# A change to a kernel

A Trainium2 kernel in Tile. Each change is traced through the code before it is run; then its result is given, and at the end why.

## The inputs

From the reference program:

~~~python
D_MODEL = 2048
BATCH = 1
SEQ = 512
DEPTH = 1
CHUNK = 64
PLE_DIM = 256
EPS = 1e-6
A_HEADS = 8
A_HEAD_DIM = 128
A_WIDTH = A_HEADS * A_HEAD_DIM
IDX_HEADS = 16
IDX_DIM = 64
TOPK_MAX = 256
R_HEADS = 8
R_KEY_DIM = 128
R_VAL_DIM = 128
R_WIDTH = R_HEADS * R_VAL_DIM
ROPE_BASE = 10000.0
N_BUCKETS = 32
MAX_DISTANCE = 128
SPLITS = (A_WIDTH, A_WIDTH, A_WIDTH, A_WIDTH,
          IDX_HEADS * IDX_DIM, IDX_DIM, IDX_HEADS,
          R_HEADS * R_KEY_DIM, R_HEADS * R_KEY_DIM,
          R_WIDTH, R_WIDTH,
          D_MODEL, D_MODEL)
IN_WIDTH = int(sum(SPLITS))
SPLIT_POINTS = tuple(int(s) for s in np.cumsum(SPLITS)[:-1])
kernel_name = 'hybrid_dsa_retention_gated_block'
_drawn_inputs = setup_inputs
def setup_inputs(seed: int = 0) -> dict:
    key = jax.random.key(seed)
    ks = jax.random.split(key, 14)
    f32 = jnp.float32
    x = jax.random.normal(ks[0], (BATCH, SEQ, D_MODEL), f32)
    p = jax.random.normal(ks[1], (DEPTH, BATCH, SEQ, PLE_DIM), f32)
    offsets = jax.random.randint(ks[2], (BATCH, 1), 0, 64) * CHUNK
    positions = (offsets + jnp.arange(SEQ)[None, :]).astype(jnp.int32)
    w_in = jax.random.normal(ks[3], (DEPTH, D_MODEL, IN_WIDTH), f32) * D_MODEL ** -0.5
    norm_gain = 1.0 + 0.02 * jax.random.normal(ks[4], (DEPTH, D_MODEL), f32)
    w_a_out = jax.random.normal(ks[5], (DEPTH, A_WIDTH, D_MODEL), f32) * A_WIDTH ** -0.5
    w_b_out = jax.random.normal(ks[6], (DEPTH, R_WIDTH, D_MODEL), f32) * R_WIDTH ** -0.5
    w_o = jax.random.normal(ks[7], (DEPTH, D_MODEL, D_MODEL), f32) * D_MODEL ** -0.5
    ret_gn_gain = 1.0 + 0.02 * jax.random.normal(ks[8], (DEPTH, R_WIDTH), f32)
    w_ple = jax.random.normal(ks[9], (DEPTH, PLE_DIM, D_MODEL), f32) * PLE_DIM ** -0.5
    w_ple_gate = jax.random.normal(ks[10], (DEPTH, D_MODEL, D_MODEL), f32) * D_MODEL ** -0.5
    rel_bias = 0.5 * jax.random.normal(ks[11], (N_BUCKETS, A_HEADS), f32)
    final_gain = 1.0 + 0.02 * jax.random.normal(ks[12], (D_MODEL,), f32)
    return {'x': x, 'p': p, 'positions': positions, 'w_in': w_in, 'norm_gain': norm_gain,
            'w_a_out': w_a_out, 'w_b_out': w_b_out, 'w_o': w_o, 'ret_gn_gain': ret_gn_gain,
            'w_ple': w_ple, 'w_ple_gate': w_ple_gate, 'rel_bias': rel_bias,
            'final_gain': final_gain}
def setup_inputs(seed=0):
    import zlib
    import numpy as np
    out = dict(_drawn_inputs(seed))
    spreads = {}
    factors = {'norm_gain': 4.383, 'ret_gn_gain': 8.0, 'rel_bias': 3.247, 'final_gain': 2.908}
    for name, (base, spread) in spreads.items():
        noise = np.random.default_rng([zlib.crc32(name.encode()), seed]).standard_normal(out[name].shape)
        drawn = base * np.exp(spread * noise) if base else spread * noise
        out[name] = __import__('jax').numpy.asarray(drawn.astype(out[name].dtype))
    for name, factor in factors.items():
        out[name] = (out[name] * factor).astype(out[name].dtype)
    return out
~~~

## The kernel

This version passes the check below. Parts that the changes do not touch are left out, as marked.

~~~python
import collections
import contextlib
import heapq
import math
import concourse.bass as bass
import concourse.tile as tile
from concourse import mybir
F32 = mybir.dt.float32
F32R = mybir.dt.float32r
BF = mybir.dt.bfloat16
F16 = mybir.dt.float16
I32 = mybir.dt.int32
AF = mybir.ActivationFunctionType
OP = mybir.AluOpType
L = 512
D = 2048
KT = D // 128
NH = 8
NT = L // 128
EPS = 1e-6
NEG = -1e30
TOFF = [0, 128, 384, 768]
JOFF = [0, 512, 1024]
IOFF = [0, 0, 256, 640]
TWO_PI_INV = 1.0 / (2.0 * math.pi)
ROUND = 12582912.0
PI_A, PI_B = 6.25, 0.03125
PI_C = 0.00193500518798828125
PI_D = 2.0 * math.pi - PI_A - PI_B - PI_C
PI_CLAMP = 3.1415925
def block_kernel(tc, xT, pT, posb, posq, w_in, w_v, w_ik, w_a, w_b, w_o, w_ple, w_gate,
                 w_gt, w_pt, fgb, tab, gains, cst, dec, out, out_a, out_b):
    nc = tc.nc
    pe, dve, act, pool, sp = nc.tensor, nc.vector, nc.scalar, nc.gpsimd, nc.sync
    with contextlib.ExitStack() as ctx:
        cp = ctx.enter_context(tc.tile_pool(name="consts", bufs=1))
        up = ctx.enter_context(tc.tile_pool(name="slots", bufs=U_BUFS))
        bp = ctx.enter_context(tc.tile_pool(name="big", bufs=BIG_BUFS))
        wp = ctx.enter_context(tc.tile_pool(name="weights", bufs=W_BUFS))
        sm = ctx.enter_context(tc.tile_pool(name="small", bufs=8))
        pp = ctx.enter_context(tc.tile_pool(name="psum", bufs=8, space=bass.MemoryType.PSUM))
        dp = ctx.enter_context(tc.tile_pool(name="dram", bufs=1, space=bass.MemoryType.DRAM))
        if MANUAL:
            ctx.enter_context(tc.manual_schedule())
        def U(name, dt=F32):
            return up.tile([128, L], dt, name=name, tag="u")
        def B(name, dt=F32):
            return bp.tile([128, 1280], dt, name=name, tag="b")
        def P(name):
            return pp.tile([128, L], F32, name=name, tag="p")
        def S(name, n):
            return sm.tile([128, n], F32, name=name, tag=f"s{n}")
        def tok(t):
            return slice(128 * t, 128 * t + 128)
        raws = []
        units = []
# ... lines 57 to 59 left out
        state = {"raw": 0, "split": 0, "rate": BG_RATE}
        in_raws = set()
        def raw(src, k0, nk, cols, plus=None):
            raws.append((src, k0, nk, cols, plus))
            return len(raws) - 1
        def block(src, chunks, cols=128):
            ids, k0 = [], 0
            for nk in chunks:
                ids.append(len(units))
                units.append((raw(src, k0, nk, cols), None, nk, cols))
                k0 += nk
            return ids
        def block_pair(s1, s2):
            b11, b12, b21, b22 = (s1, 0), (s2, 0), (s1, 8), (s2, 8)
            first = len(units)
            t = raw(*b12, 8, 128, b22)
            w11, w21, w22 = (raw(*b, 8, 128) for b in (b11, b21, b22))
            for r, plus in ((t, b11), (w11, b12), (w21, None), (w22, None), (t, w21), (t, None), (w11, None)):
                units.append((r, plus, 8, 128))
            return list(range(first, first + 7))
        def view(t, nk, cols):
            return t.rearrange("p a c -> p (a c)")[:, 0:nk * cols].rearrange("p (a c) -> p a c", c=cols)
        def add_block(r, b):
            src, k0 = b
            pool.dma_start(out=raw_tiles[r], in_=src[:, k0:k0 + 8, :], accum_op=OP.add)
        def load_to(n):
            need = max((u[0] for u in units[:n]), default=-1) + 1
            while state["raw"] < need:
# ... lines 88 to 91 left out
                else:
                    t = wp.tile([128, 8, 128], F32, name="wraw", tag="wraw", bufs=RAW_BUFS)
                sp.dma_start(view(t, nk, cols), src[:, k0:k0 + nk, :])
                raw_tiles[i] = t
                if plus is not None:
                    add_block(i, plus)
                state["raw"] += 1
        def split_to(n):
            while state["split"] < min(n, len(units)):
                i = state["split"]
                load_to(i + 1)
                r, plus, nk, cols = units[i]
# ... lines 104 to 106 left out
                if i in in_raws:
                    t = wp.tile([128, 2, 512], F32R, name="whl", tag="wraw", bufs=RAW_BUFS)
                    h, l = t[:, 0:1], t[:, 1:2]
                elif nk * cols == L:
                    h, l = (U(n, F32R).rearrange("p (a c) -> p a c", c=cols) for n in ("wh4", "wl4"))
                else:
                    h, l = (view(wp.tile([128, 8, 128], F32R, name=n, tag=n), nk, cols) for n in ("wh", "wl"))
                act.activation(h, raw, AF.Copy)
                def rest(r=r, plus=plus, l=l, raw=raw, h=h):
                    if unfinished.pop(r, None) is None:
                        return
                    dve.tensor_sub(l, raw, h.bitcast(F32))
                    if isinstance(plus, int):
                        dve.tensor_add(raw, raw, view(raw_tiles[plus], nk, cols))
                    elif plus is not None:
                        add_block(r, plus)
                unfinished[r] = rest
                later(1, rest)
                loaded[i] = (h, l)
                state["split"] += 1
        todo = collections.deque()
        bg = collections.deque()
        soon = []
        tick = [0, 0]
        def later(n, f):
            if n <= 0:
                return f()
            tick[1] += 1
            heapq.heappush(soon, (tick[0] + n, tick[1], f))
        def step():
            tick[0] += 1
            while soon and soon[0][0] <= tick[0]:
                heapq.heappop(soon)[2]()
            f = todo.popleft() if todo else None
            if f is not None:
                f()
            elif bg and tick[0] % state["rate"] == 0:
                bg.popleft()()
        def drain():
            while todo or soon:
                step()
        def ksteps(ids):
            return [(i, k) for i in ids for k in range(units[i][2])]
        def gemms(jobs, ahead=None, order=None, each=None):
            pss = [P(j[4]) for j in jobs]
            seqs = [ksteps(j[0]) for j in jobs]
            late = order is not None
            order = order or range(len(seqs[0]))
            for s in order:
                for ps, seq, (_, w, parts, c, _) in zip(pss, seqs, jobs):
                    i, k = seq[s]
                    if k == 0:
                        split_to(i + (ahead or AHEAD) - (late and s > 0))
                        load_to(i + AHEAD + LOADS)
                    h, l = loaded[i]
                    a, b = parts[s][0][:, c], parts[s][1][:, c]
                    o = ps[:w.stop - w.start, c]
                    pe.matmul(o, h[:, k, w], a, start=(s == order[0]), stop=False)
                    pe.matmul(o, h[:, k, w], b, start=False, stop=False)
                    pe.matmul(o, l[:, k, w], a, start=False, stop=(s == order[-1]))
                    step()
                if each is not None:
                    each(s)
            return pss
        ALL = slice(0, L)
        def gemm(ids, parts, name, c=ALL, order=None):
            return gemms([(ids, slice(0, 128), parts, c, name)], order=order)[0]
        LO, HI = slice(0, 256), slice(256, 512)
        PRODUCTS = ("s3", "a11", "a12", "s4", "s2", "a22", "s1")
        def gemm_pair(ids, X, done, late=False):
            p, v, q, r = (P("ps_" + n) for n in ("p", "v", "q", "r"))
            E = {}
            def copy(n, src):
                E[n] = U(n)
                act.activation(E[n], src, AF.Copy)
            def out(f, x, y, i, c):
                t = U("e_t")
                f(t, x, y)
                done(t[:, LO], t[:, HI], i, c)
            def last():
                copy("e3", p)
                out(dve.tensor_sub, p, E["pv"], 1, HI)
                out(dve.tensor_add, r, E["e3"], 1, LO)
# ... lines 190 to 218 left out
        def combos(lo, hi, name, keep=None):
            X = {n: [None] * 8 for n in PRODUCTS}
            T = {}
            def parts(n, k, src, sign=1.0):
                t = U(name + n, F32R)
                act.activation(t[:, LO], src, AF.Copy, scale=sign)
                if sign > 0:
                    dve.tensor_sub(t[:, HI], src, t[:, LO].bitcast(F32))
                else:
                    dve.scalar_tensor_tensor(t[:, HI], src, sign, t[:, LO].bitcast(F32), op0=OP.mult, op1=OP.subtract)
                if keep is None:
                    X[n][k] = t
                else:
                    later(6, lambda: sp.dma_start(keep(n, k), t.bitcast(F32)))
            def sums(k):
                x, y = lo(k), hi(k)
                t1, t2 = T[k] = U("t1"), U("t2")
                dve.tensor_sub(t2[:, LO], x[:, LO], x[:, HI])
                dve.tensor_sub(t1[:, LO], x[:, HI], y[:, HI])
                dve.tensor_sub(t1[:, HI], x[:, LO], t1[:, LO])
                dve.tensor_sub(t2[:, HI], y[:, LO], t1[:, HI])
# ... lines 240 to 253 left out
        X_STEPS = 4
        K8 = (8, 8)
        col = lambda g, m: w_in[g + m]
        AQ, AK, AZ, IQ, RQ, RK, RZ, GA, GB = 0, 8, 16, 24, 32, 40, 48, 56, 72
# ... lines 258 to 270 left out
        PAIRED = [m + 8 * i for m in range(8) for i in range(2)]
# ... lines 272 to 277 left out
        g_sb = cp.tile([128, 40], F32, name="g_sb")
# ... lines 279 to 292 left out
        cs = cp.tile([128, 130], F32, name="cs")
        ident, invf, halfpi = cs[:, 0:128], cs[:, 128:129], cs[:, 129:130]
        pos_i = U("pos_i", I32)
        posq_i = cp.tile([128, 128], I32, name="posq_i")
        tb = cp.tile([128, 65], F32, name="tb")
        ones = cp.tile([128, 128], F32, name="ones")
        dve.memset(ones, 1.0)
        mhalf = cp.tile([128, 16], F32, name="mhalf")
# ... lines 301 to 303 left out
        def rms_acc(src, k, c=ALL):
            sq = U("sq")
            act.activation(sq[:, c], src, AF.Square)
            i = k % 2
            if acc[i] is None:
                acc[i] = sq
            else:
                (pool, dve)[i].tensor_add(acc[i][:, c], acc[i][:, c], sq[:, c])
        warm = U("warm", BF)
        dve.memset(warm, 0.0)
        wact = cp.tile([128, 16], F32, name="wact")
# ... lines 315 to 318 left out
        def x_split(k):
            h = U("hh", F32R)
            l = U("hl", F32R)
            act.activation(h, xs[k], AF.Copy, scale=ng[:, k:k + 1])
            dve.scalar_tensor_tensor(l, xs[k], ng[:, k:k + 1], h.bitcast(F32), op0=OP.mult, op1=OP.subtract)
            hparts.append((h, l))
        def rstd_nat(name, ts=range(NT)):
            ps = P("ps_ms")
            for t in ts:
                pe.matmul(ps[:, t:t + 1], acc[0][:, tok(t)], ones[:, 0:1], start=True, stop=True)
            r = cp.tile([128, NT], F32, name=name)
            c = slice(ts[0], ts[-1] + 1)
            dve.tensor_scalar(r[:, c], ps[:, c], 1.0 / D, EPS, op0=OP.mult, op1=OP.add)
            pool.tensor_tensor(r[:, c], r[:, c], mhalf[:, c], op=OP.pow)
            return r
        def bcast(r, name, ts=range(NT)):
            ps = P("ps_bc")
            for t in ts:
                pe.matmul(ps[:, tok(t)], r[:, t:t + 1].to_broadcast([128, 128]), ident, start=True, stop=True)
            o = U(name)
            c = slice(128 * ts[0], 128 * ts[-1] + 128)
            act.activation(o[:, c], ps[:, c], AF.Copy)
            return o, ps
# ... lines 342 to 359 left out
        def iq_split(ps):
            ta = U("ta", F32R)
            tz = U("tz", F32R)
            act.activation(ta[0:64, 128:], ps[0:64, 128:], AF.Copy)
            act.activation(tz[64:128, 128:], ps[64:128, 128:], AF.Copy)
            dve.tensor_sub(ta[64:128, 128:], ps[0:64, 128:], ta[0:64, 128:].bitcast(F32))
            dve.tensor_sub(tz[0:64, 128:], ps[64:128, 128:], tz[64:128, 128:].bitcast(F32))
            return ta, tz
        R = {}
# ... lines 369 to 371 left out
        def f_sum():
            dve.tensor_add(acc[0], acc[0], acc[1])
        def f_rnat():
            R["nat"] = rstd_nat("r_nat")
            acc[0] = acc[1] = None
            r2w = cp.tile([128, NT], F32, name="r2w")
            dve.tensor_mul(r2w, R["nat"], R["nat"])
            dve.tensor_scalar(r2w, r2w, 2.0 ** -5, None, op0=OP.mult)
            R["r2w"] = r2w
        wq = cp.tile([128, NT, 16], F32, name="wq")
# ... lines 382 to 399 left out
        def f_keys2():
            kn, kmv, krs = R["k"]
            kd = U("kd")
            for t in range(NT):
                c = slice(128 * t, 128 * t + 64)
                for s in range(2):
                    dve.tensor_scalar(kd[:, 128 * t + 64 * s:128 * t + 64 * s + 64], kn[:, c],
                                      kmv[:, 2 * t:2 * t + 1], krs[:, t:t + 1], op0=OP.subtract, op1=OP.mult)
            R["kd"] = kd
        def f_keys3():
            ps = P("ps_kT")
            for t in range(NT):
                pe.transpose(ps[:, tok(t)], R["kd"][:, tok(t)], ident)
            ikh = U("ikh", F32R)
            ikl = U("ikl", F32R)
            act.activation(ikh, ps, AF.Copy)
            dve.tensor_sub(ikl, ps, ikh.bitcast(F32))
            R["ik"] = ikh, ikl
        relf = U("relf")
        thr = cp.tile([128, 128], F32, name="thr")
        d2 = cp.tile([128, 2, 32], F16, name="d2")
        d_back = cp.tile([128, 1], F32, name="d_back")
        def f_bcast():
            R["b"] = bcast(R["nat"], "r_b")[0]
        def f_pos():
# ... lines 425 to 430 left out
            dl = R["dl"] = cp.tile([128, 32], F32, name="dl")
# ... lines 432 to 436 left out
        def f_table1():
            R["pd"] = P("ps_d")
            pe.matmul(R["pd"][:, 0:128], R["d8"][:, 0:1].to_broadcast([128, 128]), ident, start=True, stop=True)
        def f_table2():
            d8, dl = R["d8"], R["dl"]
            dve.max(d8, R["pd"][:, 0:128])
            e = cp.tile([128, 1], F32, name="d_exp")
            dve.tensor_scalar(e.bitcast(I32), d8[:, 0:1].bitcast(I32), 0x7F800000, None, op0=OP.bitwise_and)
            dve.tensor_scalar(e, e, 2.0 ** -100, None, op0=OP.max)
            up_to = cp.tile([128, 1], F32, name="d_up")
# ... lines 447 to 452 left out
        def f_rope1():
            ang = U("ang")
            dve.tensor_copy(ang, pos_i)
            dve.tensor_scalar(ang, ang, invf, None, op0=OP.mult)
            kk = U("kk")
            dve.tensor_scalar(kk, ang, TWO_PI_INV, ROUND, op0=OP.mult, op1=OP.add)
            dve.tensor_scalar(kk, kk, ROUND, None, op0=OP.subtract)
            R["ang"], R["kk"] = ang, kk
        def f_turns(i):
            ang = R["ang"]
            for c in (PI_A, PI_B, PI_C, PI_D)[2 * i:2 * i + 2]:
                dve.scalar_tensor_tensor(ang, R["kk"], -c, ang, op0=OP.mult, op1=OP.add)
            if i:
                dve.tensor_scalar(ang, ang, PI_CLAMP, -PI_CLAMP, op0=OP.min, op1=OP.max)
        def f_rope2():
            ang = R["ang"]
            st = U("st")
            act.activation(st, ang, AF.Sin)
            dve.scalar_tensor_tensor(ang, ang, -1.0, ang, op0=OP.mult, op1=OP.max)
            ct = U("ct")
            act.activation(ct, ang, AF.Sin, scale=-1.0, bias=halfpi)
            dve.tensor_scalar(st[0:64, :], st[0:64, :], -1.0, None, op0=OP.mult)
            R["ct"], R["st"] = ct, st
# ... lines 476 to 500 left out
        def index_tile(m, ix):
            if m > 1:
                todo.extend(N3)
            for s in range(2):
                for t in range(1, NT):
                    todo.append(lambda s=s, t=t: index_score(2 * m + s, ix[s], t))
# ... lines 507 to 511 left out
        mneg = cp.tile([128, 1280], BF, name="mneg")
        def f_masks():
            for t in range(1, NT):
                o = IOFF[t] + 128 * t + 64
                dve.memset(R["isc"][0:64, o:o + 64], -3.2e38)
            dve.memset(mneg[:, 0:128], 0.0)
            dve.memset(mneg[0:64, 64:128], NEG)
        todo.append(f_masks)
        state["rate"] = BG_RATES[0]
        def topk_round(t, last):
            a = R["isc"][:, IOFF[t]:IOFF[t] + 128 * (t + 1)]
            m8 = S("m8", 8)
            dve.max(m8, a)
            dve.match_replace(out=a, in_to_replace=m8, in_values=a, imm_value=-3.39e38)
            if last:
                dve.tensor_scalar(mneg[:, TOFF[t]:TOFF[t] + 128 * (t + 1)], a, -3.3e38, NEG,
                                  op0=OP.is_gt, op1=OP.mult)
        scr = dp.tile([NH, 128, 1280], F32, name="scr")
        bias_e = {}
        def bias_mask(b, i):
            t, gs = b
            ln = 128 * (t + 1)
            if i == 0:
                bias_e[b] = bp.tile([128, 2560], F16, name="mk", tag="b")
            q = 4 * gs[i // 4] + i % 4
            dve.tensor_scalar(bias_e[b][:, ln * i:ln * i + ln], relf[:, :ln], thr[:, q:q + 1], None, op0=OP.is_ge)
        def bias_mm(b):
            t, gs = b
            ln = 128 * (t + 1)
            mk = bias_e.pop(b)
            ps = P("ps_bias")
            for n in range(len(gs)):
                for i in range(2):
                    for j in range(4):
                        m = 4 * n + j
                        pe.matmul(ps[32 * j:32 * j + 32, ln * n:ln * n + ln], d2[:, i, :], mk[:, ln * m:ln * m + ln],
                                  start=(i == 0), stop=(i == 1), tile_position=(0, 32 * j))
            return ps
        def bias_out(b, ps):
            t, gs = b
            ln = 128 * (t + 1)
            e = U("bev")
            act.activation(e[:, :ln * len(gs)], ps[:, :ln * len(gs)], AF.Copy, scale=d_back)
            for n, g in enumerate(gs):
                dst = bass.AP(tensor=scr.tensor, offset=scr.offset + 16 * (g % 8) * 1280 + TOFF[t],
                              ap=[[1280, 16], [128 * 1280, NH], [1, ln]])
                later(8 + 4 * n, lambda dst=dst, n=n: sp.dma_start(dst, e[:, ln * n:ln * n + ln]))
        def bias_banks(banks):
            for b, ps in [(b, bias_mm(b)) for b in banks]:
                bias_out(b, ps)
        hd = dp.tile([56, 128, L], F32, name="hd")
        x_at = {(n, k): hd[8 * i + k] for i, n in enumerate(PRODUCTS) for k in range(8)}
        xn = {}
        def xn_load(k):
            for i in (k, k + 8):
                xn[i] = U("xn")
                sp.dma_start(xn[i], xT[:, i, :])
        def xn_norm(k):
            for i in (k, k + 8):
                dve.scalar_tensor_tensor(xn[i], xn[i], ng[:, i:i + 1], R["b"], op0=OP.mult, op1=OP.mult)
        _, h_step = combos(lambda k: xn[k], lambda k: xn[k + 8], "h", lambda n, k: x_at[n, k])
        bg.append(lambda: xn_load(0))
        for k in range(8):
            if k < 7:
                bg.append(lambda k=k: xn_load(k + 1))
            bg.append(lambda k=k: xn_norm(k))
            bg.extend([lambda k=k, i=i: h_step(k, i) for i in range(X_STEPS)])
        bg.append(lambda: state.update(rate=BG_RATES[1]))
        for r in range(16):
            for t in range(1, NT):
                bg.append(lambda r=r, t=t: topk_round(t, r == 15))
        banks = [(t, tuple(range(8 * t + g, 8 * t + g + n))) for t, n in reversed(tuple(enumerate((4, 2, 1, 1))))
                 for g in range(0, 8, n)]
        for n in range(0, len(banks), 2):
            two = banks[n:n + 2]
            bg.extend([lambda b=b, i=i: bias_mask(b, i) for b in two for i in range(4 * len(b[1]))])
            bg.append(lambda two=two: later(6, lambda: bias_banks(two)))
        def split(src, name, lag=0):
            h = U(name + "h", F32R)
            l = U(name + "l", F32R)
            later(lag, lambda: act.activation(h, src, AF.Copy))
            later(lag and lag + 1, lambda: dve.tensor_sub(l, src, h.bitcast(F32)))
            return h, l
        def three(o, lhs, rhs, cl, cr):
            pe.matmul(o, lhs[0][:, cl], rhs[0][:, cr], start=True, stop=False)
            pe.matmul(o, lhs[0][:, cl], rhs[1][:, cr], start=False, stop=False)
            pe.matmul(o, lhs[1][:, cl], rhs[0][:, cr], start=False, stop=True)
        def values(ids, name, each=lambda s: None):
            pss = [P("ps_vn") for _ in range(NT)]
            seq = ksteps(ids)
            for s, (i, k) in enumerate(seq):
                if k == 0:
                    split_to(i + AHEAD)
                    load_to(i + AHEAD + LOADS)
                h, l = loaded[i]
                a, b = hparts[s]
                for t in range(NT):
                    pe.matmul(pss[t], a[:, tok(t)], h[:, k], start=(s == 0), stop=False)
                    pe.matmul(pss[t], a[:, tok(t)], l[:, k], start=False, stop=False)
                    pe.matmul(pss[t], b[:, tok(t)], h[:, k], start=False, stop=(s == KT - 1))
                    step()
                each(s)
            return pss
        def normal(ps, name, t, dt=F32):
            v = U(name, dt)
            act.activation(v, ps, AF.Copy, scale=R["nat"][:, t:t + 1])
            return v
        yd, bd, zd, qd, kd = (dp.tile([NH, 128, L], F32, name=n) for n in ("yd", "bd", "zd", "qd", "kd"))
        vd = dp.tile([2, 7, 128, L], F32, name="vd")
        rd = dp.tile([2, NT, 128, L], F32, name="rd")
        def retention(h):
            hc = slice(128 * (h % 4), 128 * (h % 4) + 128)
            g128 = (1.0 - 2.0 ** (-5.0 - h)) ** 128
            dect, rv = U("dect"), U("rvh")
            later(24, lambda: sp.dma_start(dect[:, 0:257], dec[:, h, :]))
            later(32, lambda: sp.dma_start(rv.rearrange("p (t c) -> p t c", t=NT),
                                           rd[h // 4, :, :, hc].rearrange("t p c -> p t c")))
            ct, st = R["ct"], R["st"]
            E = {}
            def rotate(i, o):
                E[i] = o
                b = U("rb")
                act.activation(b[0:64, :], o[64:128, :], AF.Copy)
                act.activation(b[64:128, :], o[0:64, :], AF.Copy)
                later(3, lambda: dve.tensor_mul(o, o, ct))
                later(5, lambda: dve.tensor_mul(b, b, st))
                later(7, lambda: dve.tensor_add(o, o, b))
                if i:
                    for n, f in steps:
                        later(n, f)
            def queries():
                E["qt"] = U("qt")
                dve.tensor_mul(E["qt"][:, 0:384].rearrange("p (t q) -> p t q", t=3),
                               E[0][:, 128:].rearrange("p (t q) -> p t q", t=3),
                               dect[:, None, 128:256].to_broadcast([128, 3, 128]))
            def scores():
                ps = E["ps"] = P("ps_rs")
                for t in range(NT):
                    pe.matmul(ps[:, tok(t)], E[1][:, tok(t)], E[0][:, tok(t)], start=True, stop=True)
            def decay():
                at = E["at"] = U("at")
                dve.tensor_mul(at.rearrange("p (t q) -> p t q", t=NT), E["ps"].rearrange("p (t q) -> p t q", t=NT),
                               dect[:, None, 0:128].to_broadcast([128, NT, 128]))
            def turn(src, n):
                ps = P("ps_t")
                for t in range(n):
                    pe.transpose(ps[:, tok(t)], src[:, tok(t)], ident)
                return ps[:, 0:128 * n]
            def keys(i):
                if i == 0:
                    E["pk"] = turn(E[1], 3)
                else:
                    E["kn"] = U("kn")
                    act.activation(E["kn"][:, 0:384], E["pk"], AF.Copy, scale=dect[:, 256:257])
            def states(i):
                if i == 0:
                    ps = E["ps"] = P("ps_kv")
                    for t in range(3):
                        pe.matmul(ps[:, tok(t)], E["kn"][:, tok(t)], rv[:, tok(t)], start=True, stop=True)
                elif i == 1:
                    E["s"] = U("state")
                    act.activation(E["s"][:, 0:128], E["ps"][:, 0:128], AF.Copy)
                else:
                    for t in (1, 2):
                        dve.scalar_tensor_tensor(E["s"][:, tok(t)], E["s"][:, tok(t - 1)], g128, E["ps"][:, tok(t)],
                                                 op0=OP.mult, op1=OP.add)
            def values_out(t):
                if t == 0:
                    E["py"] = P("ps_y")
                    E["st"] = S("gst", 24)
                    E["mv"] = S("gmv", 8)
                o = E["py"][:, tok(t)]
                pe.matmul(o, E["at"][:, tok(t)], rv[:, tok(t)], start=True, stop=(t == 0))
                if t:
                    pe.matmul(o, E["qt"][:, tok(t - 1)], E["s"][:, tok(t - 1)], start=False, stop=True)
            def norm():
                st, mv, py = E["st"], E["mv"], E["py"]
                for t in range(NT):
                    dve.bn_stats(st[:, 6 * t:6 * t + 6], py[:, tok(t)])
                for t in range(NT):
                    dve.bn_aggr(mv[:, 2 * t:2 * t + 2], st[:, 6 * t:6 * t + 6])
                rs = S("grs", 4)
                dve.tensor_scalar(rs, mv.rearrange("p (t c) -> p t c", c=2)[:, :, 1], EPS, None, op0=OP.add)
                pool.tensor_tensor(rs, rs, mhalf[:, 0:NT], op=OP.pow)
                E["rs"] = rs
            def scale():
                mv, rs = E["mv"], E["rs"]
                yn = U("yn")
                for t in range(NT):
                    dve.tensor_scalar(yn[:, tok(t)], E["py"][:, tok(t)], mv[:, 2 * t:2 * t + 1], rs[:, t:t + 1],
                                      op0=OP.subtract, op1=OP.mult)
                E["yn"] = yn
            def back(i):
                if i == 0:
                    E["pt"] = turn(E["yn"], NT)
                else:
                    E["yT"] = U("yT")
                    act.activation(E["yT"], E["pt"], AF.Copy, scale=gn[:, h:h + 1])
                    later(2, lambda: sp.dma_start(yd[h], E["yT"]))
            steps = [(9, queries), (24, scores), (24, lambda: keys(0)), (28, decay), (29, lambda: keys(1))]
            steps += [(n, lambda i=i: states(i)) for i, n in enumerate((39, 41, 43))]
            steps += [(51, lambda t=t: values_out(t)) for t in range(NT)]
            steps += [(57, norm), (70, scale), (90, lambda: back(0)), (94, lambda: back(1))]
            return rotate
        Xh = {n: [None] * 8 for n in PRODUCTS}
        x_wanted = collections.deque((n, k) for n in PRODUCTS for k in range(8))
        def x_load(count):
            while x_wanted and count:
                n, k = x_wanted.popleft()
                Xh[n][k] = U("h" + n, F32R)
                sp.dma_start(Xh[n][k].bitcast(F32), x_at[n, k])
                count -= 1
        for i in range(2):
            for t, ps in enumerate(values(u_rv[i], "rv")):
                act.dma_start(rd[i, t], normal(ps, "rv", t))
        for i in range(2):
            pss = values(u_av[i], "av", lambda s, i=i: x_load(2 if i else 1 + s % 2))
            vs = [normal(ps, "av", t, F32 if t == NT - 1 else F32R) for t, ps in enumerate(pss)]
            for t in range(NT - 1):
                vl = U("avl", F32R)
                dve.scalar_tensor_tensor(vl, pss[t], R["nat"][:, t:t + 1], vs[2 * t].bitcast(F32), op0=OP.mult,
                                         op1=OP.subtract)
                vs.insert(2 * t + 1, vl)
            for j, v in enumerate(vs):
                later(8 + (6 if i else 2) * j, lambda v=v, j=j, i=i: act.dma_start(vd[i, j], v if j == 6 else v.bitcast(F32)))
        state["rate"] = BG_RATES[2]
        sgb, sga, mbs = (dp.tile([16, 128, L], F32, name=n) for n in ("sgb", "sga", "mbs"))
        def gate_pair(ids, finish):
            t = B("go")
            outs = [t[:, 0:512], t[:, 512:1024]]
            have = [0, 0]
            def done(c0, c1, i, q):
                o = outs[i]
                dve.tensor_add(o[:, q], c0, c1)
                have[i] += 1
                if have[i] == 2:
                    later(1, lambda: finish(i, o))
            gemm_pair(ids, Xh, done)
        def to(dst, func):
            def finish(i, o):
                act.activation(o, o, func)
                act.dma_start(dst[i], o)
            return finish
        for h in range(NH):
            gate_pair(u_r[h], retention(h))
            for n in (2 * h, 2 * h + 1):
                d, m = ((sgb, 2 * n), (sga, 2 * n - 16))[n >= 8]
                gate_pair(u_g[n], to(d[m:m + 2], AF.Sigmoid))
        state["rate"] = BG_RATES[3]
        for n, u in enumerate(u_rz):
            y = B("y2")
            def b_out(i, o, y=y, n=n):
                act.activation(o, o, AF.Silu)
                pool.tensor_mul(o, o, y[:, L * i:L * i + L])
                pool.dma_start(out=bd[2 * n + i], in_=o)
            def y_load(y=y, n=n):
                for i in range(2):
                    sp.dma_start(y[:, L * i:L * i + L], yd[2 * n + i])
            later(16 if n else 0, y_load)
            gate_pair(u, b_out)
        for h in range(NH):
            def qk_out(i, o, h=h):
                if i == 0:
                    act.activation(o, o, AF.Copy, scale=128.0 ** -0.5)
                act.dma_start((qd, kd)[i][h], o)
            gate_pair(u_qk[h], qk_out)
        aparts = []
        av = []
        def attention_head(h):
            hc = slice(128 * (h % 4), 128 * (h % 4) + 128)
            E = {}
            mx = S("mx", 4)
            sums = S("sums", 4)
            def loads():
                for n, d in (("aq", qd), ("ak", kd)):
                    E[n] = U(n)
                    sp.dma_start(E[n], d[h])
                E["bm"] = B("bm")
                sp.dma_start(E["bm"], scr[h])
            def mask():
                dve.tensor_add(E["bm"], E["bm"], mneg)
            def values_load(i):
                if h % 4 == 0:
                    if i == 0:
                        av.clear()
                    t = U("av", F32R if i < 6 else F32)
                    av.append(t)
                    sp.dma_start(t.bitcast(F32) if i < 6 else t, vd[h // 4, i])
                if i == 6:
                    E["v"] = av[0:6:2], av[1:6:2], av[6]
            def parts(n):
                E[n + "s"] = split(E[n], n)
            def logits(t):
                ln = 128 * (t + 1)
                ps = P("ps_l")
                if t:
                    three(ps[:, :ln], E["aqs"], E["aks"], tok(t), slice(0, ln))
                else:
                    pe.matmul(ps[:, :ln], E["aq"][:, tok(t)], E["ak"][:, 0:ln], start=True, stop=True)
                lg = E["bm"][:, TOFF[t]:TOFF[t] + ln]
                dve.tensor_tensor_reduce(out=lg, in0=ps[:, :ln], in1=lg, scale=1.0, scalar=-3e38,
                                         op0=OP.add, op1=OP.max, accum_out=mx[:, t:t + 1])
            def exps():
                nm = S("nm", 4)
                dve.tensor_scalar(nm, mx, -1.0, None, op0=OP.mult)
                for t in range(NT):
                    lg = E["bm"][:, TOFF[t]:TOFF[t] + 128 * (t + 1)]
                    act.activation(lg, lg, AF.Exp, bias=nm[:, t:t + 1], accum_out=sums[:, t:t + 1])
            def normalize():
                ri = S("ri", 4)
                dve.reciprocal(ri, sums)
                for t in range(NT):
                    lg = E["bm"][:, TOFF[t]:TOFF[t] + 128 * (t + 1)]
                    act.activation(lg, lg, AF.Copy, scale=ri[:, t:t + 1])
            def turn(i):
                ps = E["pt", i] = P("ps_pt")
                js = [(0, t) for t in range(4)] if i == 0 else [(1, 1), (1, 2), (1, 3), (3, 3)] if i == 1 \
                    else [(2, 2), (2, 3)]
                for n, (j, t) in enumerate(js):
                    pe.transpose(ps[:, tok(n)], E["bm"][:, TOFF[t] + 128 * j:TOFF[t] + 128 * j + 128], ident)
            def high(i):
                if i == 0:
                    E["p"] = B("pth", F32R), B("ptl", F32R)
                n = (512, 384, 256)[i]
                act.activation(E["p"][0][:, JOFF[i]:JOFF[i] + n], E["pt", i][:, 0:n], AF.Copy)
                if i == 1:
                    E["p3"] = U("p3")
                    act.activation(E["p3"][:, 0:128], E["pt", i][:, 384:512], AF.Copy)
            def low(i):
                n = (512, 384, 256)[i]
                c = slice(JOFF[i], JOFF[i] + n)
                dve.tensor_sub(E["p"][1][:, c], E["pt", i][:, 0:n], E["p"][0][:, c].bitcast(F32))
            seq = [(0, 0, 0)] + [(a, b, j) for j in range(1, NT - 1) for a, b in ((0, 0), (0, 1), (1, 0))] \
                + [(0, 0, 3), (0, 1, 0), (1, 0, 0)]
            def outs(n):
                if n == 0:
                    E["po"] = P("ps_o")
                po = E["po"]
                for i in range(3 * n, min(3 * n + 3, len(seq))):
                    a, b, j = seq[i]
                    if j == NT - 1:
                        pe.matmul(po[:, 384:], E["v"][2][:, hc], E["p3"][:, 0:128], start=False, stop=False)
                    else:
                        pe.matmul(po[:, 128 * j:], E["v"][a][j][:, hc], E["p"][b][:, JOFF[j]:JOFF[j] + L - 128 * j],
                                  start=(i == 0), stop=(i == len(seq) - 1))
                if n == 3:
                    E["oT"] = U("oT")
                    act.activation(E["oT"], po, AF.Copy)
            def gate(i):
                if i == 0:
                    E["z"] = U("z")
                    sp.dma_start(E["z"], zd[h])
                elif i == 1:
                    dve.tensor_mul(E["z"], E["z"], E["oT"])
                else:
                    aparts.append(split(E["z"], "a"))
            steps = [(-18, loads), (-5, lambda: parts("aq")), (-4, lambda: parts("ak")), (1, mask)]
            steps += [(2 * i, lambda i=i: values_load(i)) for i in range(7)]
            steps += [(n, lambda t=t: logits(t)) for t, n in enumerate((6, 7, 8, 9))]
            steps += [(10, exps), (13, normalize), (15, lambda: gate(0))]
            steps += [(19, lambda i=i: turn(i)) for i in range(3)]
            steps += [(n, lambda i=i: high(i)) for i, n in enumerate((20, 20, 21))]
            steps += [(n, lambda i=i: low(i)) for i, n in enumerate((21, 21, 22))]
            steps += [(n, lambda i=i: outs(i)) for i, n in enumerate((25, 25, 27, 27))]
            steps += [(29, lambda: gate(1)), (30, lambda: gate(2))]
            return steps
        bparts = []
        def b_load(h):
            t = U("bk")
            sp.dma_start(t, bd[h])
            later(25, lambda: bparts.append(split(t, "b", 1)))
        for n in range(NH // 2):
            if n == NH // 2 - 1:
                while bg:
                    bg.popleft()()
                for h in range(NH):
                    later(4 + 3 * h, lambda h=h: b_load(h))
                heads = [attention_head(h) for h in range(NH)]
                later(38, heads[0].pop(0)[1])
            gate_pair(u_az[n], to(zd[2 * n:2 * n + 2], AF.Silu))
        gates = collections.deque()
        def gate_load(m):
            if m < 16:
                gates.append(U("sg"))
                sp.dma_start(gates[-1], sgb[m])
        gate_load(0)
        gate_load(1)
        for h in range(NH):
            for n, f in heads[h]:
                later(max(n + HEAD * h + 10, 0), f)
        def project_b(m):
            gate_load(m + 2)
            pw = gemm(u_wb[m], bparts, "ps_w")
            s = gates.popleft()
            dve.tensor_mul(s, pw, s)
            later(4, lambda: sp.dma_start(mbs[m], s))
# ... lines 908 to 925 left out
        def r_split(m):
            rparts[m] = split(rt[m], "r", 1)
# ... lines 928 to 936 left out
            def done(c0, c1, i, q, xc=xc):
                dve.tensor_add(xc[i][:, q], xc[i][:, q], c0)
                dve.tensor_add(xc[i][:, q], xc[i][:, q], c1)
# ... lines 940 to 947 left out
        R_ORDER = [k + 8 * i for i in range(2) for k in range(7)] + [7, 15]
# ... lines 949 to 972 left out
        def residual(m):
            if m < 6:
                y = U("y")
            else:
                if m % 2 == 0:
                    ypair[m // 2] = B("y2")
                y = ypair[m // 2][:, L * (m % 2):L * (m % 2) + L]
            h, l = rparts[m]
            pool.tensor_add(y, h.bitcast(F32), l.bitcast(F32))
            ys.append(y)
        def finish_y(m, s, pw, c):
            y = ys[m]
            dve.tensor_mul(s[:, c], pw[:, c], s[:, c])
            dve.tensor_add(y[:, c], y[:, c], s[:, c])
            rms_acc(y[:, c], m, c)
            act.activation(y[:, c], y[:, c], AF.Copy, scale=fg[:, m:m + 1])
# ... lines 989 to 995 left out
        r3 = cp.tile([128, 3], F32, name="r3")
        def b_sum():
            dve.tensor_add(acc[0], acc[0], acc[1])
        def b_rms():
            ps = P("ps_mb")
            pe.matmul(ps[:, 0:1], acc[0][:, C3], ones[:, 0:1], start=True, stop=True)
            dve.tensor_scalar(r3[:, 2:3], ps[:, 0:1], 1.0 / D, EPS, op0=OP.mult, op1=OP.add)
        def turn_r():
            ps = P("ps_rn")
            for j in range(4):
                pe.transpose(ps[:, tok(j)], ys[MF + j][:, C3], ident)
            act.activation(rn, ps, AF.Copy)
        todo.extend([lambda j=j: residual(MF + j) for j in range(4)])
        todo.extend([None] * 6 + [b_sum] + [None] * 5 + [b_rms, None, None, turn_r])
        def wide(ids, parts, pss, ms, natural):
            seq = ksteps(ids)
            for s, (i, k) in enumerate(seq):
# ... lines 1013 to 1045 left out
        F = {}
        def a_rms():
            F["ra"] = rstd_nat("ra", range(3))
        def a_bc():
            F["ba"] = bcast(F["ra"], "ba", range(3))
        def a_out(m):
            e, b = (pool, F["ba"][0]) if m in (2, 5, 8, 11, 14) else (dve, F["ba"][1])
            e.tensor_mul(ys[m][:, A], ys[m][:, A], b[:, A])
            if m < 6:
                sp.dma_start(out[:, m, A], ys[m][:, A])
            elif m % 2:
                t = ypair[m // 2][:, 0:2 * L].rearrange("p (a c) -> p a c", a=2)
                o = out[:, m - 1:m + 1, A] if m < MF else out_a[:, m - MF - 1:m - MF + 1, :]
                sp.dma_start(o, t[:, :, A])
# ... lines 1060 to 1076 left out
        rl = cp.tile([128, 1], F32, name="rl")
# ... lines 1078 to 1082 left out
        act.activation(s, s, AF.Copy, scale=rl)
# ... lines 1084 to 1096 left out
MF = 12
U_BUFS = 69
BIG_BUFS = 5
W_BUFS = 3
RAW_BUFS = 7
IN_RAWS = 2
AHEAD = 3
LOADS = 5
BG_RATE = 4
BG_RATES = (2, 3, 18, 9)
HEAD = 13
WARM = 10
MANUAL = True
THR = [None, -90, -63, -45, -31, -22, -15, -11, -7, -6, -5, -4, -3, -2, -1, 0,
       1, 2, 3, 4, 5, 6, 7, 8, 12, 16, 23, 32, 46, 64, 91]
ROW = [15, 14, 13, 12, 11, 10, 9, 8, 7, 6, 5, 4, 3, 2, 1, 0,
       17, 18, 19, 20, 21, 22, 23, 24, 25, 26, 27, 28, 29, 30, 31]
def _layout(x, p, positions, w_in, norm_gain, w_a_out, w_b_out, w_o, ret_gn_gain,
# ... lines 1115 to 1117 left out
    def tiles(w, c=128):
        k, n = w.shape
        return np.ascontiguousarray(w.reshape(k // 128, 128, n // c, c).transpose(2, 1, 0, 3))
    def chans(v):
        return v.reshape(-1, 128).T
# ... lines 1123 to 1156 left out
    c[:, 128] = np.tile((10000.0 ** (-np.arange(64) / 64.0)).astype(f32), 2)
# ... lines 1158 to 1169 left out
OUTS = {"y": (128, MF, L), "ya": (128, 16 - MF, 384), "yb": (128, 512)}
def _assemble(y, ya, yb):
    import numpy as np
    def rows(t):
        return t.transpose(2, 1, 0).reshape(t.shape[2], -1)
    last = np.concatenate([rows(ya), yb])
    return np.concatenate([rows(y), last], axis=1)[None]
def kernel(**inputs):
# ... lines 1178 to 1182 left out
    args = [nc.dram_tensor(n, a.shape, mybir.dt.from_np(a.dtype), kind="ExternalInput").ap()
            for n, a in arrays.items()]
    for n, shape in OUTS.items():
        args.append(nc.dram_tensor(n, shape, F32, kind="ExternalOutput").ap())
# ... lines 1187 to 1191 left out
~~~

## The check

Each version is built for the chip and then run in the instruction-level simulator with its race detector on. The run must end, and the outputs must be finite and agree with the reference within bounds. A version can fail by a data race, a semaphore race, a deadlock, NaN or inf, wrong values, a read of memory that it has not written, or a refusal by the build. The simulator fills memory that was never written with NaN and refuses most reads of bytes that still belong to an earlier tile. Tile gives a tile its slot at its first write; tiles of one tag take their slots in the order in which the code first writes them, while other ready work may be reordered; a deadlock over slots is found when the kernel is built.

## Change 1, to the kernel above

~~~diff
--- before.py
+++ after.py
@@ -20,7 +20,7 @@
 EPS = 1e-6
 NEG = -1e30
 TOFF = [0, 128, 384, 768]
-JOFF = [0, 512, 1024]
+JOFF = [0, 512, 1024, 896]
 IOFF = [0, 0, 256, 640]
 TWO_PI_INV = 1.0 / (2.0 * math.pi)
 ROUND = 12582912.0
@@ -127,6 +127,7 @@
         todo = collections.deque()
         bg = collections.deque()
         soon = []
+        masked = []
         tick = [0, 0]
         def later(n, f):
             if n <= 0:
@@ -140,7 +141,7 @@
             f = todo.popleft() if todo else None
             if f is not None:
                 f()
-            elif bg and tick[0] % state["rate"] == 0:
+            elif bg and tick[0] % state["rate"] == 0 and not masked:
                 bg.popleft()()
         def drain():
             while todo or soon:
@@ -585,7 +586,8 @@
         for n in range(0, len(banks), 2):
             two = banks[n:n + 2]
             bg.extend([lambda b=b, i=i: bias_mask(b, i) for b in two for i in range(4 * len(b[1]))])
-            bg.append(lambda two=two: later(6, lambda: bias_banks(two)))
+            bg.append(lambda two=two: masked.append((tick[0] + 6, two)) if state["rate"] == BG_RATES[2]
+                      else later(6, lambda: bias_banks(two)))
         def split(src, name, lag=0):
             h = U(name + "h", F32R)
             l = U(name + "l", F32R)
@@ -617,7 +619,7 @@
             act.activation(v, ps, AF.Copy, scale=R["nat"][:, t:t + 1])
             return v
         yd, bd, zd, qd, kd = (dp.tile([NH, 128, L], F32, name=n) for n in ("yd", "bd", "zd", "qd", "kd"))
-        vd = dp.tile([2, 7, 128, L], F32, name="vd")
+        vd = dp.tile([2, 2 * NT, 128, L], F32, name="vd")
         rd = dp.tile([2, NT, 128, L], F32, name="rd")
         def retention(h):
             hc = slice(128 * (h % 4), 128 * (h % 4) + 128)
@@ -703,6 +705,8 @@
                 E["yn"] = yn
             def back(i):
                 if i == 0:
+                    if masked and masked[0][0] <= tick[0]:
+                        bias_banks(masked.pop()[1])
                     E["pt"] = turn(E["yn"], NT)
                 else:
                     E["yT"] = U("yT")
@@ -726,14 +730,14 @@
                 act.dma_start(rd[i, t], normal(ps, "rv", t))
         for i in range(2):
             pss = values(u_av[i], "av", lambda s, i=i: x_load(2 if i else 1 + s % 2))
-            vs = [normal(ps, "av", t, F32 if t == NT - 1 else F32R) for t, ps in enumerate(pss)]
-            for t in range(NT - 1):
+            vs = [normal(ps, "av", t, F32R) for t, ps in enumerate(pss)]
+            for t in range(NT):
                 vl = U("avl", F32R)
                 dve.scalar_tensor_tensor(vl, pss[t], R["nat"][:, t:t + 1], vs[2 * t].bitcast(F32), op0=OP.mult,
                                          op1=OP.subtract)
                 vs.insert(2 * t + 1, vl)
             for j, v in enumerate(vs):
-                later(8 + (6 if i else 2) * j, lambda v=v, j=j, i=i: act.dma_start(vd[i, j], v if j == 6 else v.bitcast(F32)))
+                later(8 + (6 if i else 2) * j, lambda v=v, j=j, i=i: act.dma_start(vd[i, j], v.bitcast(F32)))
         state["rate"] = BG_RATES[2]
         sgb, sga, mbs = (dp.tile([16, 128, L], F32, name=n) for n in ("sgb", "sga", "mbs"))
         def gate_pair(ids, finish):
@@ -758,6 +762,8 @@
                 d, m = ((sgb, 2 * n), (sga, 2 * n - 16))[n >= 8]
                 gate_pair(u_g[n], to(d[m:m + 2], AF.Sigmoid))
         state["rate"] = BG_RATES[3]
+        if masked:
+            later(12, lambda: bias_banks(masked.pop()[1]))
         for n, u in enumerate(u_rz):
             y = B("y2")
             def b_out(i, o, y=y, n=n):
@@ -776,7 +782,7 @@
                 act.dma_start((qd, kd)[i][h], o)
             gate_pair(u_qk[h], qk_out)
         aparts = []
-        av = []
+        av = [], []
         def attention_head(h):
             hc = slice(128 * (h % 4), 128 * (h % 4) + 128)
             E = {}
@@ -791,23 +797,15 @@
             def mask():
                 dve.tensor_add(E["bm"], E["bm"], mneg)
             def values_load(i):
-                if h % 4 == 0:
-                    if i == 0:
-                        av.clear()
-                    t = U("av", F32R if i < 6 else F32)
-                    av.append(t)
-                    sp.dma_start(t.bitcast(F32) if i < 6 else t, vd[h // 4, i])
-                if i == 6:
-                    E["v"] = av[0:6:2], av[1:6:2], av[6]
+                t = U("av", F32R)
+                av[h // 4].append(t)
+                sp.dma_start(t.bitcast(F32), vd[h // 4, i])
             def parts(n):
                 E[n + "s"] = split(E[n], n)
             def logits(t):
                 ln = 128 * (t + 1)
                 ps = P("ps_l")
-                if t:
-                    three(ps[:, :ln], E["aqs"], E["aks"], tok(t), slice(0, ln))
-                else:
-                    pe.matmul(ps[:, :ln], E["aq"][:, tok(t)], E["ak"][:, 0:ln], start=True, stop=True)
+                three(ps[:, :ln], E["aqs"], E["aks"], tok(t), slice(0, ln))
                 lg = E["bm"][:, TOFF[t]:TOFF[t] + ln]
                 dve.tensor_tensor_reduce(out=lg, in0=ps[:, :ln], in1=lg, scale=1.0, scalar=-3e38,
                                          op0=OP.add, op1=OP.max, accum_out=mx[:, t:t + 1])
@@ -832,28 +830,22 @@
             def high(i):
                 if i == 0:
                     E["p"] = B("pth", F32R), B("ptl", F32R)
-                n = (512, 384, 256)[i]
+                n = (512, 512, 256)[i]
                 act.activation(E["p"][0][:, JOFF[i]:JOFF[i] + n], E["pt", i][:, 0:n], AF.Copy)
-                if i == 1:
-                    E["p3"] = U("p3")
-                    act.activation(E["p3"][:, 0:128], E["pt", i][:, 384:512], AF.Copy)
             def low(i):
-                n = (512, 384, 256)[i]
+                n = (512, 512, 256)[i]
                 c = slice(JOFF[i], JOFF[i] + n)
                 dve.tensor_sub(E["p"][1][:, c], E["pt", i][:, 0:n], E["p"][0][:, c].bitcast(F32))
-            seq = [(0, 0, 0)] + [(a, b, j) for j in range(1, NT - 1) for a, b in ((0, 0), (0, 1), (1, 0))] \
-                + [(0, 0, 3), (0, 1, 0), (1, 0, 0)]
+            seq = [(0, 0, 0)] + [(a, b, j) for j in range(1, NT) for a, b in ((0, 0), (0, 1), (1, 0))] \
+                + [(0, 1, 0), (1, 0, 0)]
             def outs(n):
                 if n == 0:
                     E["po"] = P("ps_o")
                 po = E["po"]
                 for i in range(3 * n, min(3 * n + 3, len(seq))):
                     a, b, j = seq[i]
-                    if j == NT - 1:
-                        pe.matmul(po[:, 384:], E["v"][2][:, hc], E["p3"][:, 0:128], start=False, stop=False)
-                    else:
-                        pe.matmul(po[:, 128 * j:], E["v"][a][j][:, hc], E["p"][b][:, JOFF[j]:JOFF[j] + L - 128 * j],
-                                  start=(i == 0), stop=(i == len(seq) - 1))
+                    pe.matmul(po[:, 128 * j:], av[h // 4][2 * j + a][:, hc], E["p"][b][:, JOFF[j]:JOFF[j] + L - 128 * j],
+                              start=(i == 0), stop=(i == len(seq) - 1))
                 if n == 3:
                     E["oT"] = U("oT")
                     act.activation(E["oT"], po, AF.Copy)
@@ -866,7 +858,7 @@
                 else:
                     aparts.append(split(E["z"], "a"))
             steps = [(-18, loads), (-5, lambda: parts("aq")), (-4, lambda: parts("ak")), (1, mask)]
-            steps += [(2 * i, lambda i=i: values_load(i)) for i in range(7)]
+            steps += [(2 * i, lambda i=i: values_load(i)) for i in range(2 * NT) if h % 4 == 0]
             steps += [(n, lambda t=t: logits(t)) for t, n in enumerate((6, 7, 8, 9))]
             steps += [(10, exps), (13, normalize), (15, lambda: gate(0))]
             steps += [(19, lambda i=i: turn(i)) for i in range(3)]
~~~

### Trace

1. The hunks in order.
 - `JOFF` gains 896, an offset in the "b"-tag tiles `pth`/`ptl`.
 - `masked` is a Python list, and `step` stops popping `bg` while it is non-empty.
 - The bias closure appends to `masked` at rate `BG_RATES[2]`, otherwise it uses the old `later(6, ...)`.
 - `vd` grows from 7 to 8 rows.
 - `back(0)` runs deferred `bias_banks` (2 PSUM banks, 2 `bev`).
 - The value split now covers t=3 too, all F32R (tag "u").
 - A `later(12, ...)` flush follows the gate loop.
 - `av` becomes two lists, and `values_load` makes 8 tiles.
 - `logits(0)` uses `three`.
 - `high`/`low` widths become 512, 512, 256, and `p3` goes.
 - `seq` and `outs` are rewritten.

2. `JOFF` and the widths. `high(0)` writes 0:512, `high(1)` 512:1024, `high(2)` 1024:1280, and `low` writes the same columns of `ptl`; the tile has 1280. `outs` reads j=0 at 0:512, j=1 at 512:896, j=2 at 1024:1280 and j=3 at 896:1024. In `turn(1)` the blocks are (1,1),(1,2),(1,3),(3,3), so 384:512 of the bank is block (3,3), which lands at 896:1024. Each read is written first, by `high` at 20–21 and `low` at 21–22 against `outs` at 25. The columns are exact.

3. `seq` length: 1 + 3·3 + 2 = 12. `outs(n)` for n = 0..3 takes 0–2, 3–5, 6–8, 9–11, so all twelve are issued. i=0 is (0,0,0), start on the full 512 columns; i=11 is (1,0,0), stop, also full. Middle trip i=7 is (0,0,3): `po[:, 384:]`, 128 columns, matching 896:1024. The first matmul clears the bits and writes the whole bank, so the narrower ones add, as the Trainium skill's PSUM page states for a group.

4. Does `2*j + a` name the right tile? `vs` starts [v0..v3]; the insert at 2t+1 gives [v0,l0,v1,...]. At t=3 `vs[6]` is v3 and l3 goes to index 7. Rows 0..7 of `vd` are written for both i, and loads fetch `vd[h // 4, i]` for i = 0..7. For j=3, a=1 the row is 7. Indices agree.

5. Order of `av` in tracing. For h=0 the loads come at 0,2,..,14 and `outs` at 25; for h=4 at 52..66, with head 3's `outs` at 64–66. One shared list, read directly in `outs` as now, would mix these (the old code had each head take its `E["v"]` first), but there are now two lists, so head 3 still reads `av[0]`. Heads 1–3 do no loads and need only group 0, all traced by offset 14 against head 1's `outs` at 38. Closed.

6. `logits(0)`: `aqs`/`aks` are made at -5 and -4, logits at 6. `three` writes `ps[:, :128]` with start, middle, stop. The operands are F32R written by `activation` and `tensor_sub`, like t = 1..3.

7. Slots in "u" when values are split: does the eighth tile block for ever? Printed live tiles after the first `values(u_av)`: `hparts` 32, `Xh` 24 (1 + s%2 over 16 trips), `ct`, `st`, `relf`: 59. The units split ahead hold 1024 elements each and lie in `wp`, so with the 8 value tiles it is 67 of 69, where the old total is 66. A wait is possible if more tiles are live than these. The next matmuls (s=0) need only units split and finished earlier and four PSUM banks beside the four of `pss`; they free `hparts[0]`. None of that sits behind the blocked Vector write, so it resolves.

8. Second `values`: `Xh` 56 + 3 + 8 = 67. The DMAs leave on the Scalar queue at ticks 8,14,...,50, and `gemm_pair` copies on the same queue. At tick 16 six remain: 65, with 4 free; at 32 three remain: 62 plus `dect`, `rvh` is 64. The margin drops by one at most; when `gemm_pair` copies is partly left out. No printed line overfills it.

9. Deferred bias: does `bg` still finish before the flush at the last `u_az` pair? A pair of gates is 7·8 = 56 ticks, so a head is 168. The bias items are 8 bank pairs × 9, 2 × 17 and 1 × 33: 139. The first eight pairs take 9 items each. After a pop at tick b the next append falls no later than b+162, and its +6 is at most b+168, the next `back(0)`. So one pair per head follows, at least 7 in all or about 63 items. Remaining about 76 at rate 9 is 684 ticks, and 15 pairs give 840. It finishes. A few leftover `topk_round` items could cost one more pair: 85·9 = 765, still inside.

10. If it did not finish, many `mk` tiles would be written ahead of their matmuls on 5 "b" slots; step 9 keeps that away. While `masked` is non-empty, `bg` makes no new `mk`, so only two are held. With `go`, the previous `go` and one `y2` that is 5 of 5, and the second `y2` is loaded 16 ticks into its pair, after the flush at 12.

11. Can `masked.pop()` meet an empty list? The later(12) closure fails if `back(0)` of head 7 lands in those 12 ticks with an entry ripe. That `back(0)` is at 56 + lag + 90 = 146 + lag in a 168-tick head, so a lag of 22 or more is needed; the delay in `gemm_pair` is partly left out. Once popped there, a new append needs about 145 more ticks, so the list is empty at the end and no flush is queued. There is never more than one entry, since `bg` halts, so `pop()` takes the ripe one.

12. PSUM at `back(0)`: two `ps_bias`, one `ps_t`, four of the pair, 7 of 8; `ps_y` was consumed by `scale` at 70. The Scalar reads of `ps_bias` are traced before later Scalar work, so banks come back. Two `bev` tiles join `yn`, `yT` and the pair's copies in the ten spare "u" slots; their DMAs follow 8 ticks later.

13. `scr` is complete before `bm` loads: the flush uses the `later(6)` path, its DMAs follow 8–20 ticks on, at most 26, and head 0's `loads` come at 38. Late in attention, "u" holds roughly `bparts` 16, `aparts` up to 16, `av` 8 and about a dozen more, under 69.

14. Forecast. No wrong index or unwritten read was found; the remaining danger is slot pressure in step 8 and the flush timing of step 11. The riskiest new access is the j=3 read of `pth`/`ptl` at 896:1024, closed by `n = (512, 512, 256)[i]` in both `high` and `low`. A pass is expected.

Verdict before the run: it passes the check (chance of passing: 80 in 100).

### Result

The version passed the check.

## Why change 1 passed

A near version produced NaN or inf:

~~~text
NonfiniteError: scr_1109 has 12288 nan elements, 7.5%
~~~

From that version to this one:

~~~diff
--- before.py
+++ after.py
@@ -587,5 +587,5 @@
             two = banks[n:n + 2]
             bg.extend([lambda b=b, i=i: bias_mask(b, i) for b in two for i in range(4 * len(b[1]))])
-            bg.append(lambda two=two, n=n: masked.append((tick[0] + 6, two)) if n < 2 * NH
+            bg.append(lambda two=two: masked.append((tick[0] + 6, two)) if state["rate"] == BG_RATES[2]
                       else later(6, lambda: bias_banks(two)))
         def split(src, name, lag=0):
~~~

The easiest place to break was the hand-over from `masked` to `scr`. An entry in `masked` leaves only through `back(0)` of a head in the `u_r` loop, or through the `if masked:` flush, which is tested once, right after the `rate` is set to `BG_RATES[3]`. An entry added later has no consumer. `while bg:` runs the remaining closures but never empties `masked`.

The near version deferred by index, `n < 2 * NH`. That covers n = 0, 2, ..., 14, the eight pairs of t = 3 and t = 2, whenever their masks finish. Its message counts 12288 NaN elements, 7.5% of 128·1280 = 163840, one head's part of `scr`. A t = 2 bank writes 16·384 = 6144 of those, so exactly one t = 2 pair is missing. Likely it is the eighth, masked after the single `if masked:` test and left in the list.

The printed line decides by time instead: `state["rate"] == BG_RATES[2]`. While that holds, a consumer is still ahead. Afterwards the closure takes `later(6, lambda: bias_banks(two))`. The rule comes from the code; the message shows that the unwritten part of `scr` is read.

On a chip. No chip run of this version is shown, and a pass in the simulator leaves that open.

The trace in hindsight. The forecast was right. The trace counted the deferral well: step 9's nine items per pair, 139 in all and at least seven pairs flushed fit the near message, which lacks one pair. Step 13 names the line's effect, "the flush uses the `later(6)` path", without asking what sends a late pair there. The rate test as guard against a stranded entry was never stated, and step 14 put the remaining danger in the slot pressure of step 8 and the flush timing of step 11, and called the `pth`/`ptl` read the riskiest new access. Steps 7, 8 and 11 rested on partly left-out lines (`split_to`, `gemm_pair`). The pass settles the slot doubts of steps 7, 8 and 10 and the empty-list doubt of step 11.

To carry over. When work is put on a list that only certain later points empty, check for each entry that such a point still lies ahead when it is added; a test on the entry's index does not show that, a test on the phase does.
